# A change to a kernel

A Trainium2 kernel in raw Bass. Each change is traced through the code before it is run; then its result is given, and at the end why.

## The inputs

From the reference program:

~~~python
D_MODEL = 1024
BATCH = 1
SEQ = 256
DEPTH = 2
N_EVEN = (DEPTH + 1) // 2
N_ODD = DEPTH // 2
A_WIDTH = D_MODEL // 2
A_GROUP = 128
A_GROUPS = A_WIDTH // A_GROUP
A_CHUNK = 128
LN_EPS = 1e-5
B_WIDTH = D_MODEL // 2
B_HEAD = 64
B_HEADS = B_WIDTH // B_HEAD
LORA_W = 64
LORA_A = 64
LORA_G = 128
GN_EPS = 64e-5
SHIFT_W = 3 * B_WIDTH + LORA_W + LORA_A + LORA_G
EVEN_IN = 2 * A_WIDTH + SHIFT_W
C_HEAD = 64
C_HEADS = D_MODEL // C_HEAD
C_PATTERNS = ((128, 1), (512, 4), (2048, 16))
Q_BLOCK = 128
NEG_INF = -1e30
D_FF = 2816
CONV_WIDTH = 3
RMS_EPS = 1e-6
N_EVEN_2 = (DEPTH + 1) // 2
N_ODD_2 = DEPTH // 2
N_SUB = 3
FFN_RES = 0.5
D_FF_2 = ((8 * D_MODEL // 3 + 127) // 128) * 128
POOL_WINDOWS = (2, 4, 8, 16)
POOL_GROUPS = len(POOL_WINDOWS)
POOL_DIM = D_MODEL // 2
POOL_GROUP_DIM = POOL_DIM // POOL_GROUPS
D_SSM = D_MODEL
SSD_HEADDIM = 64
SSD_HEADS = D_SSM // SSD_HEADDIM
SSD_GROUPS = 2
D_STATE = 128
CONV_K = 4
CONV_DIM = D_SSM + 2 * SSD_GROUPS * D_STATE
def setup_inputs(seed=0):
    out = dict(first_inputs(seed))
    for name, value in second_inputs(seed + 1).items():
        if name != "x":
            out[name + "_2"] = value
    for name, value in third_inputs(seed + 2).items():
        if name != "x":
            out[name + "_3"] = value
    return out
def setup_inputs(seed=0):
    import zlib
    import numpy as np
    out = dict(_drawn_inputs(seed))
    spreads = {}
    factors = {'ev_ln_g': 5.213,
     'ev_ln_b': 4.75,
     'ev_b_s': 3.521,
     'ev_w2': 6.523,
     'ev_a0': 2.914,
     'ev_k_k': 8.0,
     'ev_k_a': 6.025,
     'ev_gn_g': 6.441,
     'ev_gn_b': 5.47,
     'od_norm': 8.0,
     'pool_scale_2': 5.388,
     'ssd_conv_b_2': 6.823,
     'ssd_d_2': 6.97,
     'ssd_norm_g_2': 3.486,
     'mla_q_norm_g_2': 8.0,
     'mla_kv_norm_g_2': 7.605,
     'gla_out_norm_3': 3.205,
     'conv_b_3': 4.033}
    for name, (base, spread) in spreads.items():
        noise = np.random.default_rng([zlib.crc32(name.encode()), seed]).standard_normal(out[name].shape)
        drawn = base * np.exp(spread * noise) if base else spread * noise
        out[name] = jnp.asarray(drawn.astype(out[name].dtype))
    for name, factor in factors.items():
        out[name] = (out[name] * factor).astype(out[name].dtype)
    return out
~~~

## The kernel

This version passes the check below. Parts that the changes do not touch are left out, as marked.

~~~python
from contextlib import ExitStack
import numpy as np
import concourse.bass as bass
from concourse import mybir
F32 = mybir.dt.float32
F32R = mybir.dt.float32r
I32 = mybir.dt.int32
ALU = mybir.AluOpType
ACT = mybir.ActivationFunctionType
P = 128
T = 256
NCH = T // P
# ... lines 13 to 20 left out
STREAM = [
    ("ev_in", "A", 11), ("ev_out", "B", 4), ("ffn0", "F", 33),
    ("qkv", "A", 12), ("od_out", "B", 4), ("ffn1", "F", 33),
    ("ffn2", "F", 33), ("ab_in", "A", 13), ("ab_out", "B", 6), ("ffn3", "F", 33),
# ... lines 25 to 50 left out
CONSTS = [("ident", 128), ("eps", 4), ("tri", 256), ("ones", 128), ("blk64", 128)]
# ... lines 52 to 59 left out
def shape_constants():
    s, t = np.arange(P)[:, None], np.arange(P)[None, :]
    c = np.zeros((P, NCONST), np.float32)
    j = CCOL["tri"]
    c[:, j:j + 128], c[:, j + 128:j + 256] = s <= t, s < t
    c[:, CCOL["ident"]:CCOL["ident"] + P] = np.eye(P)
    c[:, CCOL["ones"]:CCOL["ones"] + P] = 1
# ... lines 67 to 104 left out
class Steps:
# ... lines 106 to 112 left out
    def at(self, name):
        return self.known[name] if self.known is not None else 1
def three_blocks(nc, dram, out, counts):
    S = Steps(counts)
    stack = ExitStack()
    with stack:
# ... lines 119 to 172 left out
        ps = [stack.enter_context(nc.psum_tensor(f"ps{i}", [P, 512], F32)) for i in range(8)]
# ... lines 174 to 176 left out
        z_free = sem("z_free")
# ... lines 178 to 186 left out
        def after(name):
            return steps[name.split(":")[0]], S.at(name)
# ... lines 189 to 209 left out
        ones, ident, blk64, tri = C("ones"), C("ident"), C("blk64"), C("tri", 256)
# ... lines 211 to 219 left out
        zbase, n = {}, 0
        for name in order:
            zbase[name] = n
# ... lines 223 to 285 left out
        def a_unit(pe, n, bank, i=0, blocks=2, ks=KD, parts=None, mid=None, short=False):
# ... lines 287 to 369 left out
        def scaled_pe_sums(pe, tag):
            for k, w in ((0, "six"), (6, "pair3")):
                pe.wait_ge(*after(f"pool:{tag}.{w}"))
                done = token_sums(pe, ps[6], k, lambda c: slice(c, c + 1), ones[:, 0:1], int(k == 0), k == 6)
# ... lines 374 to 396 left out
                                         stop=b == 1 and k == KD - 1, skip_group_check=True)
                done.then_inc(unit_done, 1)
                if u == 0:
                    norm_pe_over(pe, tag)
        def scaled_dve(dve, tag, gain):
            for q in range(4):
                for b in (2 * q, 2 * q + 1):
                    dve.wait_ge(*after(f"act:{tag}.hi{b}"))
                    done = dve.scalar_tensor_tensor(out=h_lo[:, b], in0=x[:, b], scalar=gain(b), in1=h_hi[:, b],
                                                    op0=ALU.mult, op1=ALU.subtract)
                done.then_inc(*step(f"dve:{tag}.lo{q}"))
        def square_tiles(tag, kb):
            return [(0, 2), (2, 2), (4, 2), (6, 1), (7, 1)] if tag in STAGES else [(k, 2) for k in range(0, kb, 2)]
        def norm_act_squares(act, tag, src, kb, eps, ready, dst=0):
            for q, (k, n) in enumerate(square_tiles(tag, kb)):
                for w in ready(q):
                    act.wait_ge(*w)
                act.activation(hf[:, dst + k:dst + k + n], src[:, k:k + n], ACT.Square).then_inc(*step(f"act:{tag}.sq{q}"))
                if q == 0 and tag != "ev":
                    act.activation(root[:, 2:3], eps_at[eps], ACT.Sqrt)
        def norm_act_root(act, tag, size, eps):
            act.wait_ge(*after(f"pe:{tag}.ss"))
            if tag in TWICE:
                sums = ps[norm_banks(tag)[0]]
                act.activation(twice_root[:, 0:2], sums[:, 1:4:2], ACT.Sqrt, scale=1.0 / size,
                               bias=eps_at[1e-12]).then_inc(*step(f"act:{tag}.rms"))
                act.activation(twice_root[:, 2:4], sums[:, 0:4:2], ACT.Sqrt, scale=1.0 / size,
                               bias=eps_at[eps]).then_inc(*step(f"act:{tag}.rms1"))
                return
            act.activation(root[:, 0:2], ps[norm_banks(tag)[0]][:, 0:2], ACT.Sqrt, scale=1.0 / size,
                           bias=eps_at[eps]).then_inc(*step(f"act:{tag}.rms"))
        def norm_act_parts(act, tag, kb, shift=None, dst=0):
            for k in range(kb):
                if tag == "ev" and k % 4 == 0:
                    first_hi(act, k // 4)
                act.wait_ge(*after(f"dve:{tag}.h{k}"))
                src, dest = hf[:, dst + k], h_hi[:, dst + k]
                done = act.activation(dest, src, ACT.Copy) if shift is None else \
                    act.activation(dest, src, ACT.Identity, bias=shift(k))
                done.then_inc(*step(f"act:{tag}.hi{k}"))
            if tag in TWICE:
                act.wait_ge(*after(f"pe:{tag}.over1"))
                act.activation(rstd[:], ps[2][:, 0:T], ACT.Copy).then_inc(*step(f"act:{tag}.over1"))
        def norm_banks(tag):
            return (6, 7) if tag in scaled else (2, 3) if tag in ("mla.kv", "mla.q") else (4, 7) if tag in ("ffn1", "ffn5") else (0, 7) if tag in STAGES else (6, 7)
        def norm_pool(pool, tag):
            if tag in TWICE:
                return
            if tag in scaled:
                scaled_pool(pool, tag)
                return
            for q in range(3):
                pool.wait_ge(*after(f"act:{tag}.sq{q}"))
                pool.tensor_tensor(hf[:, 2 * q], hf[:, 2 * q], hf[:, 2 * q + 1],
                                   ALU.add).then_inc(*step(f"pool:{tag}.pair{q}"))
        def keep_warm(pe, n, bank=1, tag=None):
            for _ in range(n):
                if tag == "ev":
                    pe.matmul(ps[bank][:, 0:T], once[:, 0:P], once[:], start=True, stop=True)
                else:
                    pe.matmul(ps[bank][:, 0:T], ones, tri, start=True, stop=True)
        def token_sums(pe, sums, k, cols, weights, starts, last):
            for c in range(NCH):
                for e in range(2):
                    t = c * P + 64 * e
                    done = pe.matmul(sums[64 * e:64 * e + 64, cols(c)], hf[:, k, t:t + 64], weights, start=c < starts,
                                     stop=last and c == 1, skip_group_check=True)
            return done
        def norm_pe(pe, tag, kb, dst=0):
            if tag in scaled:
                return
            if tag not in STAGES:
                norm_pe_sums(pe, tag, kb, dst)
                norm_pe_over(pe, tag)
                return
            sums, warm = ps[norm_banks(tag)[0]], 6 if tag in ("ffn1", "ffn5") else 1
            if tag in TWICE:
                norm_pe_twice(pe, tag, sums, warm)
                return
            for k, w in ((0, "pool:{}.pair0"), (2, "pool:{}.pair1"), (4, "pool:{}.pair2"), (6, "act:{}.sq3"), (7, "act:{}.sq4")):
# ... lines 477 to 482 stand in the diff
                pe.wait_ge(load_sem("first"), 16)
            norm_pe_over(pe, tag)
            keep_warm(pe, 2, warm, tag)
        def norm_pe_twice(pe, tag, sums, warm):
            w = list(TWICE).index(tag)
            for q, (k0, n) in enumerate(square_tiles(tag, KD)):
                pe.wait_ge(*after(f"act:{tag}.sq{q}"))
                for k in range(k0, k0 + n):
                    done = token_sums(pe, sums, k, lambda c: slice(2 * c, 2 * c + 2), twice_w[:, w, k], int(k == 0), k == KD - 1)
            done.then_inc(*step(f"pe:{tag}.ss"))
            keep_warm(pe, 1, warm)
            for j, (made, name, at) in enumerate((("rstd", "over", norm_banks(tag)[1]), ("rstd1", "over1", 2))):
                pe.wait_ge(*after(f"dve:{tag}.{made}"))
                for c in range(NCH):
                    done = pe.matmul(ps[at][:, c * P:(c + 1) * P],
                                     twice_rtok[:, 2 * j + c:2 * j + c + 1].broadcast_to([P, P]), ident,
                                     start=True, stop=True)
                done.then_inc(*step(f"pe:{tag}.{name}"))
            keep_warm(pe, 1, warm)
        def norm_pe_sums(pe, tag, kb, dst=0):
            sums = norm_banks(tag)[0]
            for k in range(kb):
                if k % 2 == 0:
                    pe.wait_ge(*after(f"act:{tag}.sq{k // 2}"))
                done = token_sums(pe, ps[sums], dst + k, lambda c: slice(c, c + 1), ones[:, 0:1], int(k == 0), k == kb - 1)
            done.then_inc(*step(f"pe:{tag}.ss"))
        def norm_pe_over(pe, tag):
            over = norm_banks(tag)[1]
            pe.wait_ge(*after(f"dve:{tag}.rstd"))
            for c in range(NCH):
                done = pe.matmul(ps[over][:, c * P:(c + 1) * P], rtok[:, c:c + 1].broadcast_to([P, P]), ident,
                                 start=True, stop=True)
            done.then_inc(*step(f"pe:{tag}.over"))
        def norm_dve(dve, tag, src, kb, gain, shift=None, dst=0, split=True, to=None):
            norm_dve_root(dve, tag)
            norm_dve_parts(dve, tag, src, kb, gain, shift, dst, split, to)
        def norm_dve_root(dve, tag):
            dve.wait_ge(*after(f"act:{tag}.rms"))
            if tag in TWICE:
                dve.reciprocal(twice_rtok[:, 0:2], twice_root[:, 0:2]).then_inc(*step(f"dve:{tag}.rstd"))
                dve.wait_ge(*after(f"act:{tag}.rms1"))
                dve.reciprocal(twice_rtok[:, 2:4], twice_root[:, 2:4]).then_inc(*step(f"dve:{tag}.rstd1"))
                return
            dve.reciprocal(rtok[:], root[:, 0:2]).then_inc(*step(f"dve:{tag}.rstd"))
        def twice_tables(dve):
            ones_at = twice_w[:].rearrange("p a k b -> p (a k) b")[:, :, 0]
            dve.tensor_copy(ones_at, ones[:, 0:2 * KD])
            for w, name in enumerate(TWICE.values()):
                g, square = V(name, 0, KD), twice_w[:, w, :, 1]
                dve.tensor_tensor(square, g, g, ALU.mult).then_inc(*step(f"dve:twice.sq{w}"))
                dve.wait_ge(*after(f"dve:twice.sq{w}"))
                dve.tensor_scalar(square, square, 1e-6, None, ALU.add)
                done = dve.tensor_tensor(twice_g[:, w], g, (V("norm_g_2", 0, KD), V("norm_mix_3", 0, KD))[w], ALU.mult)
            done.then_inc(*step("dve:twice.tables"))
        def twice_scaled(dve, tag, k, n):
            if k == 0:
                dve.wait_ge(*after(f"act:{tag}.over1"))
            for b in range(k, k + n):
                dve.scalar_tensor_tensor(out=x[:, b], in0=x[:, b], scalar=V(TWICE[tag], b), in1=rstd[:], op0=ALU.mult,
                                         op1=ALU.mult).then_inc(*step(f"dve:{tag}.re{b}"))
        def norm_dve_parts(dve, tag, src, kb, gain, shift=None, dst=0, split=True, to=None):
            dve.wait_ge(*after(f"pe:{tag}.over"))
            rstd_over = ps[norm_banks(tag)[1]][:, 0:T]
            for k in range(kb):
                dve.scalar_tensor_tensor(out=hf[:, dst + k] if to is None else to[:, k], in0=src[:, k],
                                         scalar=gain(k), in1=rstd_over, op0=ALU.mult,
                                         op1=ALU.mult).then_inc(*step(f"dve:{tag}.h{k}"))
            for q in range(kb // 2 if split else 0):
                dve.wait_ge(*after(f"act:{tag}.hi{2 * q + 1}"))
                k = dst + 2 * q
                if shift is None:
                    done = dve.tensor_tensor(h_lo[:, k:k + 2], hf[:, k:k + 2], h_hi[:, k:k + 2], ALU.subtract)
                else:
                    for j in range(2):
                        done = dve.scalar_tensor_tensor(out=h_lo[:, k + j], in0=hf[:, k + j], scalar=shift(k + j),
                                                        in1=h_hi[:, k + j], op0=ALU.add, op1=ALU.subtract)
                done.then_inc(*step(f"dve:{tag}.lo{q}"))
        DOWN_BANKS = {"dil": (2, 3, 0, 1), "mla": (2, 3, 0, 1)}
        def residual_dve(dve, tag, last_unit, factor=None, between=None):
            if tag in TWICE:
# ... lines 563 to 603 left out
        def groups(eng, name, first, number, body):
            b = BASE[name]
            peel = 3 if zbase[name] < 3 and first == 0 else 0
# ... lines 607 to 616 left out
        def a_stage_pe(pe, name, parts, ch, by_token=0, half_last=False, ks=KD, before={}):
            b = BASE[name]
            def one(n, i):
                if zbase[name] >= 3 or n - b >= 3:
                    pe.wait_ge(z_free, zbase[name] + n - b - 2 + i * 3)
                a_unit(pe, n, (n - b) % 3, i, ks=ks, parts=parts if n == b else None)
            groups(pe, name, 0, ch - half_last, one)
            if half_last:
                pe.wait_ge(z_free, zbase[name] + ch - 3)
                a_unit(pe, b + ch - 1, (ch - 1) % 3, 0, blocks=1, ks=ks)
            for l in range(ch, ch + by_token):
                if l in before:
                    before[l]()
                pe.wait_ge(z_free, zbase[name] + l - 2)
# ... lines 631 to 652 left out
        def a_stage_dve(dve, name, ch=None, behind={}):
# ... lines 654 to 658 left out
            dve.wait_ge(z_free, zbase[name] + count[name])
        FFN_TURNS = 9
# ... lines 661 to 703 left out
        def ffn_pe(pe, name, parts):
            f = int(name[3:])
            conv = name in conv_ffns
            def up(m, n, i):
# ... lines 708 to 711 left out
                if m >= 2:
                    if conv:
                        pe.wait_ge(z_free, zbase[name] + m - 1 + i * 2)
# ... lines 715 to 723 left out
        def ffn_act(act, name):
            f = int(name[3:])
            conv = name in conv_ffns
            def up(m, n, i):
                e = m % 2
                c = nconv[name] if conv else 0
                if name in scaled:
# ... lines 731 to 733 left out
                    act.wait_ge(z_free, zbase[name] + m + 1 + i * 2)
# ... lines 735 to 772 left out
        def ffn_dve(dve, name):
            f = int(name[3:])
            conv = name in conv_ffns
            def up(m, n, i):
                e = m % 2
                if conv:
# ... lines 779 to 795 left out
                    else:
                        dve.wait_ge(z_free, zbase[name] + m + 1 + i * 2)
# ... lines 798 to 912 left out
        tri2 = tri.rearrange("p (e t) -> p e t", e=2)
# ... lines 914 to 923 left out
        def ev_act_loads(act):
            s = load_sem("ev")
# ... lines 926 to 932 left out
            act.dma_start(gb_rel[32:33], dram["const"][0:1, CCOL["ones"]:CCOL["ones"] + 8]).then_inc(load_sem("rel"), 16)
            act.dma_start(ev_rows[0:1], dram["ev_rows"].rearrange("(a p) n -> a p n", a=1)).then_inc(s, 16)
        def ev_pool(pool):
            pool.wait_ge(load_sem("ev"), 96)
            pool.tensor_tensor(ev_ws, ev_ws, by_block(tri[:, 0:P], 4), ALU.mult).then_inc(*step("pool:ev.ws"))
# ... lines 938 to 961 left out
        def ev_pe_early(pe):
# ... lines 963 to 966 left out
            for l in range(2, EV_UNITS):
                if l == 3:
                    pe.wait_ge(z_free, zbase["ev_in"] + 2)
                    for k in range(4):
                        done = pe.matmul(ps[6][:, 0:T], ones, raw[:, k], start=k == 0, stop=k == 3)
                    done.then_inc(*step("pe:ev.mean"))
                if l == 5:
                    pe.wait_ge(*after("act:ev.sq"))
                    for k in range(4):
                        done = pe.matmul(ps[7][:, 0:T], ones, ev_sq[:, k], start=k == 0, stop=k == 3)
                    done.then_inc(*step("pe:ev.var"))
                if l == 6:
                    pe.wait_ge(load_sem("ev"), 96)
# ... lines 980 to 987 left out
                    for c in range(NCH):
                        done = pe.matmul(ps[3 + c][:], ones[0:1], ev_rows[0:1, 0], start=False, stop=True)
# ... lines 990 to 1011 left out
                if l >= 3:
                    pe.wait_ge(z_free, zbase["ev_in"] + l - 2)
# ... lines 1014 to 1021 left out
        def ev_pe(pe):
            raw, pm = ev_raw, ev_pm
            pe.wait_ge(z_free, zbase["ev_in"] + EV_UNITS)
# ... lines 1025 to 1030 left out
            for c in range(NCH):
                pe.matmul(ps[3 + c][:], ones[0:1], ev_rows[0:1, 1], start=True, stop=False, skip_group_check=True)
# ... lines 1033 to 1051 left out
            keep_warm(pe, 3, 5)
# ... lines 1053 to 1182 left out
        def ev_pe_values(pe, c, at, first):
            for h in range(8):
                pe.matmul(bank(at, 4, P)[ev_rows_of(h), h // 2], ev_v[:, c, 64 * h:64 * h + 64], ev_m4[c][:, h, 0],
                          start=first and h < 2, stop=False, skip_group_check=True)
        def ev_pe_corrections(pe, c, at):
            for h in range(8):
                done = pe.matmul(bank(at, 4, P)[ev_rows_of(h), h // 2], ev_u[:, h], ev_m4[c][:, h, 2], start=False, stop=h > 5,
# ... lines 1190 to 1231 left out
        def ev_act_early(act):
            raw, pm = ev_raw, ev_pm
            for l in range(EV_UNITS):
# ... lines 1235 to 1238 left out
                if 3 <= l < 10:
                    act.wait_ge(z_free, zbase["ev_in"] + l)
# ... lines 1241 to 1390 left out
        def ev_dve(dve):
            raw, pm = ev_raw, ev_pm
            dve.wait_ge(z_free, zbase["ev_in"] + EV_UNITS)
# ... lines 1394 to 1668 left out
        def dil_copied(what, j):
            return z_free, zbase["qkv"] + DIL_ORDER.index((what, j)) + 1
        def dil_pe(pe):
# ... lines 1672 to 1679 left out
            for l, (what, _) in enumerate(DIL_ORDER):
# ... lines 1681 to 1686 left out
                if l >= 2:
                    pe.wait_ge(z_free, zbase["qkv"] + l - 1)
# ... lines 1689 to 1692 left out
            pe.wait_ge(z_free, zbase["qkv"] + 12)
# ... lines 1694 to 1701 left out
        def dil_act(act):
            b = BASE["qkv"]
            act.dma_start(dl_bias, dram["c_dil"]).then_inc(load_sem("dil"), 16)
            for l, (what, j) in enumerate(DIL_ORDER):
# ... lines 1706 to 1708 left out
                if "dil" in scaled:
                    if what == "v":
                        act.wait_ge(z_free, zbase["qkv"] + l)
# ... lines 1712 to 1731 left out
        def dil_dve(dve):
            b = BASE["qkv"]
            for l in range(16):
# ... lines 1735 to 1741 left out
                if "dil" in scaled and l < 12 and DIL_ORDER[l][0] != "v":
# ... lines 1743 to 1746 left out
                    if l > 0:
                        dve.wait_ge(z_free, zbase["qkv"] + l)
# ... lines 1749 to 1777 left out
        def mla_pe(pe):
            b, z = BASE["mla_in"], zbase["mla_in"]
# ... lines 1780 to 1839 left out
        def mla_act(act):
            b, z = BASE["mla_in"], zbase["mla_in"]
# ... lines 1842 to 1971 left out
        sd_cbT = carve(17312, 2, NCH, P)
        sd_btok = carve(17824, 2, P)
        sd_prev = carve(18080, 1024)
        sd_dm = [carve(19104 + 512 * e, 2, NCH, P) for e in range(2)]
        sd_ce = [carve(20128 + 256 * e, 2, P) for e in range(2)]
        sd_y = carve(13056, 8, T)
        CONV_UNITS = 6
        def conv_blocks(u):
            return [(j, (j + 8) % 12) for j in (2 * u, 2 * u + 1)]
        def ssd_pool(pool):
            pool.wait_ge(load_sem("ssd"), 32)
            pool.wait_ge(z_free, zbase["ab_in"] + 9)
            a, b = sd_u, sd_pa
            for j, w in enumerate((1, 2, 4, 8)):
                if j:
                    pool.wait_ge(*after(f"pool:ssd.w{j - 1}"))
                    a, b = (sd_pa, sd_pb) if j % 2 else (sd_pb, sd_pa)
                pool.tensor_tensor(b[:, j:4, w:T], a[:, j:4, w:T], a[:, j:4, 0:T - w], ALU.add)
                pool.tensor_copy(b[:, j:4, 0:w], a[:, j:4, 0:w]).then_inc(*step(f"pool:ssd.w{j}"))
            pool.wait_ge(*after("pool:ssd.w3"))
            for g in range(4):
                src = sd_pb if g % 2 else sd_pa
                done = pool.tensor_tensor(sd_pd[:, g], src[:, g], sd_count[:, g], ALU.mult)
            done.then_inc(*step("pool:ssd.mean"))
            pool.wait_ge(*after("pool:ssd.mean"))
            pool.tensor_tensor(sd_pd, sd_pd, sd_u, ALU.subtract).then_inc(*step("pool:ssd.d"))
            for j in range(3):
                s = slice(2 * j, 2 * j + 2)
                pool.wait_ge(*after(f"dve:ssd.yz{j}"))
                pool.tensor_tensor(hf[:, s], sd_y[:, s], sd_y[:, s], ALU.mult).then_inc(*step(f"pool:ssd.gsq{j}"))
                if j == 1:
                    pool.wait_ge(*after("pool:ssd.gsq1"))
                    pool.tensor_tensor(hf[:, 0:2], hf[:, 0:2], hf[:, 2:4], ALU.add).then_inc(*step("pool:ssd.gs0"))
                if j == 2:
                    pool.wait_ge(*after("pool:ssd.gsq2"))
                    pool.tensor_tensor(hf[:, 4], hf[:, 4], hf[:, 5], ALU.add).then_inc(*step("pool:ssd.gs1"))
        SD_Y_BANK = (6, 7, 6, 7)
        def ssd_pe(pe):
            for l in range(count["ab_in"]):
                n = BASE["ab_in"] + l
                if l == 6:
                    pe.wait_ge(*after("act:ssd.silu1"))
                    for g in range(2):
                        for c in range(NCH):
                            t = slice(c * P, (c + 1) * P)
                            done = pe.matmul(bank(3, 2, NCH, P)[:, g, c], sd_cb[:, 8 + g, t], sd_cb[:, 10 + g, t],
                                             start=True, stop=True)
                    done.then_inc(*step("pe:ssd.cb"))
                    for g in range(2):
                        done = pe.transpose(bank(4, 2, P)[:, g], sd_cb[:, 8 + g, 0:P], ident)
                    done.then_inc(*step("pe:ssd.bT"))
                if l == 10:
                    pe.wait_ge(*after("act:ssd.silu5"))
                    pe.wait_ge(*after("dve:ssd.cbT"))
                    pe.wait_ge(*after("act:ssd.btok"))
                    for c in range(NCH):
                        for b in range(8):
                            done = pe.transpose(bank(3 + 2 * c + b // 4, 4, P)[:, b % 4], sd_cb[:, b, c * P:(c + 1) * P], ident)
                    done.then_inc(*step("pe:ssd.xT"))
                    pe.wait_ge(*after("dve:ssd.adt"))
                    for c in range(NCH):
                        t = slice(c * P, (c + 1) * P)
                        pe.transpose(ps[7][:, 16 * c:16 * c + 16], sd_dt[0:16, t], ident[0:16, 0:16])
                        done = pe.transpose(ps[7][:, 32 + 16 * c:48 + 16 * c], sd_adt[0:16, t], ident[0:16, 0:16])
                    done.then_inc(*step("pe:ssd.dtT"))
                if l == 11:
                    pe.wait_ge(*after("dve:ssd.dtT"))
                    for c in range(NCH):
                        pe.matmul(ps[7][:, 16 * c:16 * c + 16], tri[:, 0:P], sd_adtT[:, c], start=True, stop=True)
                    done = pe.matmul(ps[7][:, 32:48], ones, sd_adtT[:, 0], start=True, stop=True)
                    done.then_inc(*step("pe:ssd.acs"))
                if l == 12:
                    pe.wait_ge(*after("dve:ssd.dend0"))
                    for c in range(NCH):
                        done = pe.matmul(ps[7][0:16, c * P:(c + 1) * P], sd_adtT[:, c], tri[:, 0:P], start=True, stop=True)
                    done.then_inc(*step("pe:ssd.row"))
                pe.wait_ge(z_free, zbase["ab_in"] + l - 2)
                a_unit(pe, n, l % 3, blocks=1 if l == 12 else 2, parts="ssd" if l == 0 else None, short=l in (1, 6))
            def outer(p):
                for e in range(2):
                    done = pe.matmul(bank((p + 1) % 2, 2, T)[:, e], sd_sel[0:16, 2 * p + e],
                                     sd_row[0:16].rearrange("p c t -> p (c t)"), start=True, stop=True)
                done.then_inc(*step(f"pe:ssd.a{p}"))
            def warm(n):
                for _ in range(n):
                    pe.matmul(ps[4][:, 0:T], ones, tri, start=True, stop=True)
            queue = [(l, kk, b) for l in range(2) for kk in range(2) for b in range(8)]
            def fill(n):
                for l, kk, b in queue[:n]:
                    u = BASE["ab_out"] + l
                    s, c = u % SLOTS, (8 * kk + b) * P
                    if kk == 0 and b == 0:
                        pe.wait_ge(lo_ready[s], u // SLOTS + 1)
                        if l == 0:
                            pe.wait_ge(*after("dve:ssd.plo"))
                    done = product(pe, down_block(b, False), (w_hi[:, s, c:c + P], w_lo[:, s, c:c + P]), h_hi[:, 2 * l + kk],
                                   h_lo[:, 2 * l + kk], l == 0 and kk == 0 and b % 2 == 0, False, skip_group_check=True)
                    if kk == 1 and b == 7:
                        done.then_inc(unit_done, 1)
                del queue[:n]
# ... lines 2072 to 2077 stand in the diff
                done = pe.matmul(bank(2 + g // 2, 2, T)[:, g % 2], sd_pw[:, g], sd_pd[:, g], start=True, stop=True)
            done.then_inc(*step("pe:ssd.pool"))
            pe.wait_ge(z_free, zbase["ab_in"] + 13)
            outer(1)
            warm(1)
            pe.wait_ge(*after("dve:ssd.xdec"))
            for g in range(2):
                done = pe.matmul(ps[6 + g][:], sd_btok[:, g], sd_xdec[:, 8 * g:8 * g + 8].rearrange("p h v -> p (h v)"),
                                 start=True, stop=True)
                done.then_inc(*step(f"pe:ssd.prev{g}"))
            warm(1)
            for p in range(1, 9):
                if p < 7:
# ... lines 2091 to 2098 stand in the diff
                    pe.wait_ge(*after(f"act:ssd.prev{q // 2}" if q < 4 else f"dve:ssd.y{q // 2 - 2}"))
                pe.wait_ge(*after(f"dve:ssd.g{q}"))
                o = [ps[SD_Y_BANK[q // 2]][64 * e:64 * e + 64, T * (q % 2):T * (q % 2) + T] for e in range(2)]
                for e in range(2):
                    pe.matmul(o[e][:, 0:P], sd_xdt[:, 0, 2 * q + e], sd_dm[q % 2][:, e, 0], start=True, stop=True)
                for e in range(2):
                    pe.matmul(o[e][:, P:T], sd_xdt[:, 1, 2 * q + e], sd_dm[q % 2][:, e, 1], start=True, stop=False)
                if q == 4:
                    pe.wait_ge(*after("act:ssd.prev1"))
                for e in range(2):
                    h = 2 * q + e
                    done = pe.matmul(o[e][:, P:T], sd_prev[:, 64 * h:64 * h + 64], sd_ce[q % 2][:, e], start=False, stop=True)
                done.then_inc(*step(f"pe:ssd.y{q}"))
            sums = ps[1]
            fill(4)
            pe.wait_ge(*after("pool:ssd.gs0"))
            for c in range(NCH):
                for b in range(2):
                    pe.matmul(sums[:, 2 * c:2 * c + 1], hf[:, b, c * P:(c + 1) * P], ones[:, 0:1],
                              start=b == 0 and c == 0, stop=b == 1 and c == 1, skip_group_check=True)
            pe.wait_ge(*after("pool:ssd.gs1"))
            for c in range(NCH):
                pe.matmul(sums[:, 2 * c + 1:2 * c + 2], hf[:, 4, c * P:(c + 1) * P], ones[:, 0:1], start=False, stop=False,
                          skip_group_check=True)
            fill(2)
            pe.wait_ge(*after("act:ssd.gsq3"))
            for c in range(NCH):
                for b in (6, 7):
                    done = pe.matmul(sums[:, 2 * c + 1:2 * c + 2], hf[:, b, c * P:(c + 1) * P], ones[:, 0:1],
                                     start=False, stop=b == 7 and c == 1, skip_group_check=True)
            done.then_inc(*step("pe:ssd.gss"))
            fill(2)
            pe.wait_ge(*after("dve:ssd.rs"))
            for g in range(2):
                for c in range(NCH):
                    done = pe.matmul(bank(0, 2, T)[:, g, c * P:(c + 1) * P],
                                     hroot[:, 1, 2 * c + g:2 * c + g + 1].broadcast_to([P, P]), ident,
                                     start=True, stop=True)
            done.then_inc(*step("pe:ssd.gover"))
            fill(len(queue))
            for l in range(2, 6):
                pe.wait_ge(*after(f"dve:ssd.ylo{l - 2}"))
                far, end = l >= 4, l == 5
                b_unit(pe, BASE["ab_out"] + l, 0, lambda kk: e_hi[:, 2 * l + kk - KD] if far else h_hi[:, 2 * l + kk],
                       lambda kk: e_lo[:, 2 * l + kk - KD] if far else h_lo[:, 2 * l + kk],
                       False, end, "ssd" if end else None)
        def ssd_act(act):
            s = load_sem("ssd")
            act.dma_start(sd_const, dram["c_ssd"]).then_inc(s, 16)
            act.dma_start(sd_pw, dram["pool_w"].rearrange("p (g n) -> p g n", g=4)).then_inc(s, 16)
            for l in range(count["ab_in"]):
                n = BASE["ab_in"] + l
                if l == 7:
                    act.wait_ge(*after("pe:ssd.bT"))
                    act.activation(sd_btok, bank(4, 2, P), ACT.Copy).then_inc(*step("act:ssd.btok"))
                if l == 12:
                    act.wait_ge(*after("pe:ssd.row"))
                    act.activation(sd_row[0:16].rearrange("p c t -> p (c t)"), ps[7][0:16, 0:T],
                                   ACT.Copy).then_inc(*step("act:ssd.row"))
                act.wait_ge(unit_done, n + 1)
                o = ps[l % 3]
                if l < 8:
                    done = act.activation(mix[:, 512 * l:512 * l + 512], o[:], ACT.Copy)
                elif l == 8:
                    act.activation(sd_u[:, 3], o[:, 0:T], ACT.Copy)
                    done = act.activation(sd_z[:, 0], o[:, T:2 * T], ACT.Silu)
                elif l < 12:
                    done = act.activation(mix[:, 512 * l:512 * l + 512], o[:], ACT.Silu)
                else:
                    done = act.activation(sd_z[:, 7], o[:, 0:T], ACT.Silu)
                done.then_inc(z_free, 1)
                if l < 12:
                    hi(act, n + SLOTS)
                if 0 <= l - 1 < CONV_UNITS:
                    act.wait_ge(z_free, zbase["ab_in"] + l)
                    for j, k in conv_blocks(l - 1):
                        done = act.activation(sd_cb[:, k], sd_raw[:, j], ACT.Identity, scale=V("ssd_conv_w_2", 36 + k),
                                              bias=V("ssd_conv_b_2", k))
                    done.then_inc(*step(f"act:ssd.tap{l - 1}"))
                if 0 <= l - 3 < CONV_UNITS:
# ... lines 2179 to 2181 left out
                if l == 7:
                    act.wait_ge(z_free, zbase["ab_in"] + 7)
# ... lines 2184 to 2211 left out
            hi(act, BASE["ab_in"] + 12 + SLOTS)
# ... lines 2213 to 2225 left out
        def ssd_dve(dve):
# ... lines 2227 to 2231 left out
            for l in range(count["ab_in"]):
                if l == 7:
                    dve.wait_ge(*after("pe:ssd.cb"))
                    dve.tensor_tensor(sd_cbT, bank(3, 2, NCH, P), tri[:, 0:P].unsqueeze(1).unsqueeze(1).broadcast_to([P, 2, NCH, P]),
# ... lines 2236 to 2259 left out
                if l < 12:
                    lo(dve, BASE["ab_in"] + l + SLOTS)
# ... lines 2262 to 2274 left out
            for p in range(9):
# ... lines 2276 to 2292 left out
                if q >= 0 and q % 2 == 1:
# ... lines 2294 to 2299 left out
                    if q == 1:
                        dve.wait_ge(z_free, zbase["ab_in"] + 13)
# ... lines 2302 to 2304 left out
            lo(dve, BASE["ab_in"] + 12 + SLOTS)
# ... lines 2306 to 2354 left out
        def gla_pe(pe):
            g = BASE["gla_in"]
            def forget():
                pe.wait_ge(load_sem("gla"), 48)
                pe.wait_ge(z_free, zbase["gla_in"] + 5)
                for c in range(NCH):
                    pe.matmul(ps[3 + c][:], gl_lr[:, c * P:(c + 1) * P], gl_up[0:16], start=True, stop=False)
                for c in range(NCH):
                    done = pe.matmul(ps[3 + c][:], ones[0:1], gl_forget[0:1], start=False, stop=True)
# ... lines 2364 to 2373 left out
            def inner():
# ... lines 2375 to 2384 left out
                done.then_inc(*step("pe:gla.at"))
            def state():
                pe.wait_ge(z_free, zbase["gla_in"] + 9)
# ... lines 2388 to 2404 left out
            def squares():
                for h in range(4):
                    pe.wait_ge(*after(f"pool:gla.gpair{h}"))
                    done = token_sums(pe, ps[6], 2 * h, lambda c: slice(4 * c + h, 4 * c + h + 1), ones[:, 0:1], NCH, True)
# ... lines 2409 to 2420 left out
            for l, (kind_, j) in enumerate(GL_ORDER):
# ... lines 2422 to 2427 left out
                pe.wait_ge(z_free, zbase["gla_in"] + l - 1)
# ... lines 2429 to 2441 left out
            pe.wait_ge(z_free, zbase["gla_in"] + 27)
# ... lines 2443 to 2447 left out
        def gla_act(act):
# ... lines 2449 to 2482 left out
            def gate():
                act.wait_ge(z_free, zbase["gla_in"] + 13)
# ... lines 2485 to 2512 left out
            act.wait_ge(z_free, zbase["gla_in"] + 27)
# ... lines 2514 to 2523 left out
        def gla_dve(dve):
# ... lines 2525 to 2539 left out
            def masked():
                dve.wait_ge(*after("pe:gla.at"))
                for j in range(2):
                    done = dve.tensor_tensor(gl_am[:, 2 * j:2 * j + 2], bank(6 + j, 2, NCH, P),
                                             tri[:, 0:P].unsqueeze(1).unsqueeze(1).broadcast_to([P, 2, NCH, P]), ALU.mult)
# ... lines 2545 to 2606 left out
        with nc.Block() as block:
            @block.sync
            def _(sp):
# ... lines 2610 to 2638 left out
                at = SLOTS
                for s in MOD_FIRST:
                    b, each = BASE[s], MOD_EACH[s]
                    if s in ("ffn0", "ffn3"):
                        units(at, b + 5)
                        at = b + 5
                        sp.wait_ge(*after("dve:ev.res4" if s == "ffn0" else "dve:ssd.res4"))
                        sp.dma_start(m_cs, dram["c"].partition_broadcast(P)).then_inc(load_sem("c"), 16)
                    units(at, b + 6)
# ... lines 2648 to 2660 left out
                    at = b + 8 + 3 * (FFN_TURNS - 1)
                units(at, UNITS)
# ... lines 2663 to 2669 left out
            def _(pe):
                pe.wait_ge(*after("pool:once"))
                keep_warm(pe, 5, 1, "ev")
# ... lines 2673 to 2779 left out
def lay_out(a):
    at = {}
# ... lines 2782 to 2786 left out
    at["ev_in"] = ev_in
    at["ev_out"] = lambda: b_units(a["ev_w_out"][0])
    at["ffn0"] = lambda: ffn_units(a["ff_w_up"][0], a["ff_w_down"][0])
# ... lines 2790 to 2792 left out
    at["qkv"] = qkv
    at["od_out"] = lambda: b_units(a["od_w_out"][0])
    at["ffn1"] = lambda: ffn_units(a["ff_w_up"][1], a["ff_w_down"][1])
    for i in range(4):
        at[f"ffn{2 + i}"] = lambda i=i: ffn_units(a["ffn_w13_2"][i // 2, i % 2], a["ffn_w2_2"][i // 2, i % 2])
    def ab_in():
# ... lines 2799 to 2801 left out
    at["ab_in"] = ab_in
    at["ab_out"] = lambda: b_units(a["ab_w_out_2"][0])
# ... lines 2804 to 2819 left out
    at["mla_in"], at["gla_in"] = mla_in, gla_in
    at["mla_o"] = lambda: b_units(a["mla_w_o_2"][0])
    at["br_gla"] = lambda: b_units(a["w_branch_gla_3"][0])
    at["br_moba"] = lambda: b_units(a["w_branch_moba_3"][0])
    at["mix_out"] = lambda: b_units(a["w_out_3"][0])
    at["ffn6"] = lambda: ffn_units(a["w_up_3"][0], a["w_down_3"][0])
    weights = np.empty((UNITS, P, UNIT), np.float32)
    for name, _, n in STREAM:
        got = at[name]()
# ... lines 2829 to 2886 left out
~~~

## The check

Each version is built for the chip and then run in the instruction-level simulator with its race detector on. The run must end, and the outputs must be finite and agree with the reference within bounds. A version can fail by a data race, a semaphore race, a deadlock, NaN or inf, wrong values, a read of memory that it has not written, or a refusal by the build. The simulator fills memory that was never written with NaN and refuses most reads of bytes that still belong to an earlier tile.

## Change 1, to the kernel above

~~~diff
--- before.py
+++ after.py
@@ -477,6 +477,8 @@
                 pe.wait_ge(*after(w.format(tag)))
                 done = token_sums(pe, sums, k, lambda c: slice(c, c + 1), once[:, 0:1] if tag == "ev" else ones[:, 0:1],
                                   int(k == 0), k == 7)
+                if tag != "ev" and k in (0, 2):
+                    keep_warm(pe, 1, warm, tag)
             done.then_inc(*step(f"pe:{tag}.ss"))
             keep_warm(pe, 1, warm, tag)
             if tag == "ev":
@@ -2072,6 +2074,7 @@
             pe.wait_ge(load_sem("ssd"), 32)
             pe.wait_ge(*after("act:ssd.row"))
             outer(0)
+            warm(2)
             pe.wait_ge(*after("dve:ssd.xdt"))
             pe.wait_ge(*after("pool:ssd.d"))
             for g in range(4):
@@ -2091,8 +2094,9 @@
                     pe.wait_ge(*after(f"act:ssd.ea{p - 1}"))
                     outer(p + 1)
                 if p < 3:
-                    warm(1)
+                    warm(2)
                 else:
+                    warm(2 if p == 3 else 1)
                     fill(4 if p == 8 else 2)
                 q = p - 1
                 if q % 2 == 0:
~~~

### Trace

1. The hunks in order.
- Hunk 1, `norm_pe`: for tags other than "ev", one `keep_warm` matmul after the k=0 and k=2 sums. It writes `ps[1][:, 0:T]`, or `ps[6]` for ffn1/ffn5. No semaphore changes.
- Hunk 2, `ssd_pe`: `warm(2)` after `outer(0)`, before the wait on `dve:ssd.xdt`. It writes `ps[4][:, 0:T]`.
- Hunk 3: for p=1,2 `warm(1)` becomes `warm(2)`. For p=3..8 a new `warm(2 if p == 3 else 1)` precedes `fill`. All write `ps[4][:, 0:T]`.

2. Operands. Both helpers multiply `ones` by `tri` into an fp32 region of 256 columns, which is 1 KiB in one 2 KiB bank. The passing code already issues the same matmul shape, and the operands are constants in SBUF. The build has no new shape or allocation to place.

3. Hunk 1: can the filler disturb the open sums? `norm_banks` puts the sums in bank 0 with the filler in bank 1, or in bank 4 with the filler in bank 6 for ffn1/ffn5. The Trainium skill's PSUM page says a start matmul clears the written-bits of its own bank only, so columns 0 and 1 of the sums bank keep their bits through k=7. Could a residual still be reading the filler bank? After "dil" and "mla" the down banks are (2, 3, 0, 1), and the filler is then in bank 6, outside them. The omitted residual lines hide the other readers, but no printed line shows a conflict.

4. Hunk 2: what does bank 4 hold then? At l=10 the transposes go to `bank(3 + 2 * c + b // 4, 4, P)`, so c=0, b=4..7 lands in bank 4. The pool matmuls, which write banks 2 and 3, follow `pe.wait_ge(*after("dve:ssd.xdt"))`. The old fillers also came after that wait. The new `warm(2)` has only `act:ssd.row` behind it, which reaches back to `dve:ssd.dend0`. Is xdt issued before dend0 on the vector queue? Those lines are left out. If it comes later, two engines use bank 4 unordered. This stays a possible race.

5. Hunk 3, p=1,2: `fill` has not begun, and xdt has been awaited. The second filler only rewrites `ps[4]` before any product lies there.

6. Hunk 3, p≥3: which banks does `fill` use? Eight blocks of 256 fp32 columns, with a start on every even b, need four banks. During this loop `outer` uses banks 0 and 1, `SD_Y_BANK` uses 6 and 7, and afterwards `sums` is in bank 1 and `gover` in bank 0, while the blocks are still accumulating. The body of `down_block` is left out, but only banks 2, 3, 4 and 5 remain. Bank 4 is therefore a live accumulator.

7. The queue by hand: p=3 fills kk=0, b=0,1; p=4 b=2,3; p=5 b=4,5; p=6 b=6,7; p=7 kk=1, b=0,1; p=8 b=2..5. In natural order bank 4 receives b=4,5 at p=5. At p=6, 7 and 8 `warm(1)` then hits `ps[4][:, 0:T]` with `start=True`. Any other bank order still finishes the first bank-4 pair by p=6, before the fillers at p=7 and 8.

8. Effect: the start clears the bits of the whole bank and overwrites columns 0:256 with column sums of `tri`, values up to 128. In natural order, kk=1, b=4 at p=8 has start false. It adds its product to those sums, because their bits are set. Block b=5, columns 256:512, finds its bits clear and overwrites, losing kk=0. No later start restores either, because starts occur only at l=0, kk=0. The residual takes finite, wrong blocks.

9. Is the clobber an ordering fault? Both writers are on the tensor queue, and the skill states that matmuls complete in program order, so the clobber follows deterministically. The fillers lack `skip_group_check`, while `fill` sets it. Whether the builder objects to that mix is not printed.

10. Weighing: step 8 corrupts the ab_out accumulation on every schedule, adding sums up to 128 to one block and dropping part of another. The race in step 4 would be met earlier, but it rests on unseen vector order. Nothing points to a hang, as no wait changed. The forecast is finite wrong values, with a race on bank 4 as the main alternative.

Verdict before the run: it gives wrong values (chance of passing: 3 in 100).

### Result

The version failed with a data race.

~~~text
PsumBankConflict: PSUM bank conflict (core 0): PE WRITE(ps4) and the earlier DVE READ(ps4) both use PSUM bank 4, partitions 0-31, and nothing orders them: the earlier instruction is DVE instruction #1019 and engine PE is only synchronized with DVE instructions through #1017.
Prior Instruction I-16345 : DVE TensorTensor out=[dt.float32@mix_set+512:[[21504, 128], [1, 512]]] in=[dt.float32@ps4_set:[[512, 128], [1, 512]], dt.float32@mix_set+16136:[[21504, 128], [1, 8], [0, 64]]] op=AluOpType.mult  update:S[dve_steps]++1
Current Instruction I-6201 :  PE Matmult out=[dt.float32@ps4_set:[[512, 128], [1, 256]]] in=[dt.float32@const_set+132:[[644, 128], [1, 256]], dt.float32@const_set+388:[[644, 128], [1, 128]]] start_tensor_calc=True stop_tensor_calc=True tile_size=(128, 128) tile_position=(0, 0) 
~~~

## Trying a fix

Steps 4 and 8 found both faults. For step 4, PE's matmul I-6201 writes `ps4` while DVE #1019 may still read it, PE being synchronized only through #1017; the added `warm(2)` needs a wait that covers that reader, as the one for `dve:ssd.xdt` likely does. For step 8, fillers at p above 3 must leave bank 4.

~~~diff
--- before.py
+++ after.py
@@ -2075,6 +2075,6 @@
             pe.wait_ge(*after("act:ssd.row"))
             outer(0)
+            pe.wait_ge(*after("dve:ssd.xdt"))
             warm(2)
-            pe.wait_ge(*after("dve:ssd.xdt"))
             pe.wait_ge(*after("pool:ssd.d"))
             for g in range(4):
@@ -2097,5 +2097,6 @@
                     warm(2)
                 else:
-                    warm(2 if p == 3 else 1)
+                    if p == 3:
+                        warm(2)
                     fill(4 if p == 8 else 2)
                 q = p - 1
~~~

The first fillers now follow the `dve:ssd.xdt` wait, which likely covers the read in the message. At p=3 the two fillers still precede every product of `fill`, and no later one can clear an open sum. The added fillers at p=1 and p=2 stay. The remaining risks are that `dve:ssd.xdt` stands for an instruction before #1019, and that an unseen reader holds bank 1 or 6 when the `norm_pe` fillers start. Both look small. Chance of passing: 86 in 100.

The patched version passed the check.

The run confirms that the `dve:ssd.xdt` wait covers the vector read of bank 4: only that wait was put ahead of `warm(2)`. The patched version, not run on a chip, cures the race. It gives up the fillers before that wait and those added at p=4 to 8.

"fillers at p above 3 must leave bank 4" is too wide. In step 7's natural order, itself a guess at `down_block`, those at p=4 and 5 precede bank 4's first products. No run showed step 8's fault. Hunk 1 was not tested alone.

## Why change 1 failed

Before the change the first `warm` stood behind the waits for `act:ssd.row`, `dve:ssd.xdt`, `pool:ssd.d` and `z_free`. The rule comes from the message: a bank's new writer must be ordered after its earlier reader on another engine, and the wait for xdt supplied that order.

On a chip. The skill's PSUM page says same-bank overlap raises `PSUM_COLLISION` and gives wrong reads, and an early write destroys columns 0:256 of the transposed x in bank 4.

The trace in hindsight. Step 4 asked the right question but left it as "a possible race", and step 10 ranked it below the accumulator fault. The printed code gave more: xdt has its own wait after `act:ssd.row`, and the passing kernel's first bank-4 filler in this part stood behind it. Nothing printed before the new `warm(2)` orders it after the read of bank 4. The separate later wait pointed to the unfavourable order, and the race is met before the p loop.

Step 10's "on every schedule" also leaned on `down_block`, whose body is not printed; the elimination in step 6 makes bank 4 likely. The patched version avoids that second fault: its filler in the p≥3 branch runs only at p=3, before the first `fill`.

To carry over. When a filler matmul is moved or added ahead of a wait, find the earlier reads and writes of its PSUM bank by other engines, and require that a wait before the filler, direct or through a chain of waits, covers them. Where the lines that would settle this are left out, count the order as open. If such an order is missing at an earlier instruction, the race detector stops the run before a wrong value further on can be seen.
